# A change to a kernel

A Trainium2 kernel in raw Bass for eight cores. Each change is traced through the code before it is run; then its result is given, and at the end why.

## The reference

~~~python
import jax, jax.numpy as jnp
from jax import lax
import numpy as np
D_MODEL = 1024
BATCH = 8
SEQ = 2048
DEPTH = 1
DEC_BATCH = 128
DEC_SEQ = 8
PAST_LEN = 16384
PAGE_SIZE = 128
D_A = D_MODEL
D_B = D_MODEL
K_A = 3
K_B = 31
PLE_DIM = 256
EPS = 1e-6
LN_EPS = 1e-5
SPLITS = [D_A, 2 * D_A, 3 * D_A, 4 * D_A,
          4 * D_A + D_B, 4 * D_A + 2 * D_B, 4 * D_A + 3 * D_B,
          4 * D_A + 3 * D_B + D_MODEL]
D_IN = 4 * D_A + 3 * D_B + 2 * D_MODEL
kernel_name = "hybrid_shortconv_conformer_conv_decoder_step"
def _rmsnorm(x, g):
    xf = x.astype(jnp.float32)
    y = xf * lax.rsqrt(jnp.mean(xf * xf, axis=-1, keepdims=True) + EPS)
    return (y * g.astype(jnp.float32)).astype(x.dtype)
def _layernorm(x, g, b):
    xf = x.astype(jnp.float32)
    mu = jnp.mean(xf, axis=-1, keepdims=True)
    xc = xf - mu
    var = jnp.mean(xc * xc, axis=-1, keepdims=True)
    y = xc * lax.rsqrt(var + LN_EPS) * g.astype(jnp.float32) + b.astype(jnp.float32)
    return y.astype(x.dtype)
def _causal_dwconv(x_ext, w):
    c = x_ext.shape[-1]
    return lax.conv_general_dilated(
        x_ext, w[:, None, :].astype(x_ext.dtype), window_strides=(1,), padding='VALID',
        dimension_numbers=('NWC', 'WIO', 'NWC'), feature_group_count=c)
def _layer(h, p, buf_a, buf_b, g_mix, w_in, w_conv_a, w_out_a, w_conv_b, b_conv_b,
           ln_g, ln_b, w_out_b, w_o, w_pe, g_ple, w_pg):
    u = _rmsnorm(h, g_mix)
    proj = jnp.einsum('ntd,de->nte', u, w_in)
    a_b, a_c, a_h, a_z, b_v, b_g, b_z, gate_a, gate_b = jnp.split(proj, SPLITS, axis=-1)
    s = a_c * a_h
    ext_a = jnp.concatenate([buf_a.astype(s.dtype), s], axis=1)
    ya = a_b * _causal_dwconv(ext_a, w_conv_a) * jax.nn.silu(a_z)
    ya = jnp.einsum('ntc,cd->ntd', ya, w_out_a)
    new_buf_a = ext_a[:, -(K_A - 1):]
    v = b_v * jax.nn.sigmoid(b_g)
    ext_b = jnp.concatenate([buf_b.astype(v.dtype), v], axis=1)
    c = _causal_dwconv(ext_b, w_conv_b) + b_conv_b
    yb = jax.nn.silu(_layernorm(c, ln_g, ln_b)) * jax.nn.silu(b_z)
    yb = jnp.einsum('ntc,cd->ntd', yb, w_out_b)
    new_buf_b = ext_b[:, -(K_B - 1):]
    m = jax.nn.sigmoid(gate_a) * ya + jax.nn.sigmoid(gate_b) * yb
    h = h + jnp.einsum('ntd,de->nte', m, w_o)
    pe = jnp.einsum('ntp,pd->ntd', p.astype(h.dtype), w_pe)
    pg = jax.nn.sigmoid(jnp.einsum('ntd,de->nte', _rmsnorm(h, g_ple), w_pg))
    h = h + pg * pe
    return h, new_buf_a, new_buf_b
def setup_inputs(seed: int = 0) -> dict:
    key = jax.random.key(seed)
    ks = jax.random.split(key, 24)
    f32 = jnp.float32
    def nrm(k, shape, scale):
        return jax.random.normal(k, shape, f32) * scale
    return {
        "x_prompt": nrm(ks[0], (BATCH, SEQ, D_MODEL), 1.0),
        "x_sample": nrm(ks[1], (DEC_BATCH, DEC_SEQ, D_MODEL), 1.0),
        "state_conv_a": nrm(ks[2], (DEPTH, DEC_BATCH, K_A - 1, D_A), 1.0),
        "state_conv_b": nrm(ks[3], (DEPTH, DEC_BATCH, K_B - 1, D_B), 0.5),
        "p_prompt": nrm(ks[4], (DEPTH, BATCH, SEQ, PLE_DIM), 1.0),
        "p_sample": nrm(ks[5], (DEPTH, DEC_BATCH, DEC_SEQ, PLE_DIM), 1.0),
        "g_mix": 1.0 + nrm(ks[6], (DEPTH, D_MODEL), 0.02),
        "w_in": nrm(ks[7], (DEPTH, D_MODEL, D_IN), D_MODEL ** -0.5),
        "w_conv_a": nrm(ks[8], (DEPTH, K_A, D_A), K_A ** -0.5),
        "w_out_a": nrm(ks[9], (DEPTH, D_A, D_MODEL), D_A ** -0.5),
        "w_conv_b": nrm(ks[10], (DEPTH, K_B, D_B), K_B ** -0.5),
        "b_conv_b": nrm(ks[11], (DEPTH, D_B), 0.02),
        "ln_g": 1.0 + nrm(ks[12], (DEPTH, D_B), 0.02),
        "ln_b": nrm(ks[13], (DEPTH, D_B), 0.02),
        "w_out_b": nrm(ks[14], (DEPTH, D_B, D_MODEL), D_B ** -0.5),
        "w_o": nrm(ks[15], (DEPTH, D_MODEL, D_MODEL), D_MODEL ** -0.5),
        "w_pe": nrm(ks[16], (DEPTH, PLE_DIM, D_MODEL), PLE_DIM ** -0.5),
        "g_ple": 1.0 + nrm(ks[17], (DEPTH, D_MODEL), 0.02),
        "w_pg": nrm(ks[18], (DEPTH, D_MODEL, D_MODEL), D_MODEL ** -0.5),
        "g_final": 1.0 + nrm(ks[19], (D_MODEL,), 0.02),
    }
def reference(x_prompt, x_sample, state_conv_a, state_conv_b, p_prompt, p_sample,
              g_mix, w_in, w_conv_a, w_out_a, w_conv_b, b_conv_b, ln_g, ln_b,
              w_out_b, w_o, w_pe, g_ple, w_pg, g_final):
    n_p = x_prompt.shape[0]
    hp, hs = x_prompt, x_sample
    na_p, nb_p, na_s, nb_s = [], [], [], []
    for i in range(DEPTH):
        lw = (g_mix[i], w_in[i], w_conv_a[i], w_out_a[i], w_conv_b[i], b_conv_b[i],
              ln_g[i], ln_b[i], w_out_b[i], w_o[i], w_pe[i], g_ple[i], w_pg[i])
        za = jnp.zeros((n_p, K_A - 1, D_A), hp.dtype)
        zb = jnp.zeros((n_p, K_B - 1, D_B), hp.dtype)
        hp, ba, bb = _layer(hp, p_prompt[i], za, zb, *lw)
        na_p.append(ba)
        nb_p.append(bb)
        hs, sa, sb = _layer(hs, p_sample[i], state_conv_a[i], state_conv_b[i], *lw)
        na_s.append(sa)
        nb_s.append(sb)
    y_prompt = _rmsnorm(hp, g_final)
    y_sample = _rmsnorm(hs, g_final)
    return (y_prompt, y_sample, jnp.stack(na_p), jnp.stack(nb_p), jnp.stack(na_s), jnp.stack(nb_s))
~~~

## The kernel

This version passes the check below. Parts that the changes do not touch are left out, as marked.

~~~python
import contextlib
import itertools
import numpy as np
import concourse.bass as bass
import concourse.mybir as mybir
from concourse.bass_utils import run_bass_kernel_spmd
F32 = mybir.dt.float32
BF16 = mybir.dt.bfloat16
AF = mybir.ActivationFunctionType
ALU = mybir.AluOpType
D = 1024
NCH = 8
KB = 31
EPS = 1e-6
LN_EPS = 1e-5
NTOK = 2176
V_GMIX, V_GPLE, V_BCONV, V_LNG, V_LNB = 0, 8, 16, 24, 32
V_WCA = 40
NV = 64
NPH = 8
NBL = 256
NQ = 8
NLAG = 5
NWIN = 336
CHUNKS = [(0, 512), (512, 512), (1024, 512), (1536, 512), (2048, 128)]
class Sched:
    def __init__(self, nc):
        self.nc = nc
        self.ops = []
        self.last_writer = {}
        self.readers = {}
        self.chan_count = {}
        self.inherit = {}
    def alias(self, new, old):
        got = set()
        for r in old:
            w = self.last_writer.get(r)
            if w is not None:
                got.add(w)
            got.update(self.readers.get(r, {}).values())
            got |= self.inherit.get(r, set())
        for r in new:
            self.inherit[r] = self.inherit.get(r, set()) | got
    def add(self, eng, fn, reads=(), writes=(), dma=None):
        idx = len(self.ops)
        chan = eng if dma is None else ("dma", dma)
        deps = set()
        raw = set()
        for r in reads:
            w = self.last_writer.get(r)
            if w is not None:
                deps.add(w)
                raw.add(w)
        for r in writes:
            deps |= self.inherit.pop(r, set())
            w = self.last_writer.get(r)
            if w is not None:
                deps.add(w)
            for rd in self.readers.get(r, {}).values():
                deps.add(rd)
        keep = set()
        for d in deps:
            o = self.ops[d]
            if o["chan"] == eng and dma is None:
                if eng == "pe":
                    continue
            keep.add(d)
        for r in reads:
            self.readers.setdefault(r, {})[chan] = idx
        for r in writes:
            self.last_writer[r] = idx
            self.readers[r] = {}
        seq = None
        if dma is not None:
            seq = self.chan_count.get(chan, 0) + 1
            self.chan_count[chan] = seq
        self.ops.append(dict(eng=eng, chan=chan, fn=fn, deps=keep, dma=dma, seq=seq,
                             signal=dma is not None))
        for d in keep:
            self.ops[d]["signal"] = True
        return idx
    def emit(self, final_wait_eng="sp"):
# ... lines 83 to 85 left out
        for o in ops:
            if o["dma"] is None and o["signal"]:
                cnt[o["chan"]] = cnt.get(o["chan"], 0) + 1
                o["seq"] = cnt[o["chan"]]
# ... lines 90 to 93 left out
        with contextlib.ExitStack() as st:
            sems = {}
            for c in chans:
                nm = "s_" + (c if isinstance(c, str) else "d_" + str(c[1]))
                sems[c] = st.enter_context(nc.semaphore(nm))
            block = st.enter_context(nc.Block())
            final = {}
            for o in ops:
                if o["dma"] is not None:
                    final[o["chan"]] = o["seq"] * 16
            def run(engname, e):
                waited = {}
                for o in ops:
# ... lines 107 to 109 left out
                    for d in o["deps"]:
                        od = ops[d]
                        v = od["seq"] * (16 if od["dma"] is not None else 1)
                        if v > need.get(od["chan"], 0):
                            need[od["chan"]] = v
# ... lines 115 to 120 left out
                    if o["signal"]:
                        ins.then_inc(sems[o["chan"]], 16 if o["dma"] is not None else 1)
                if engname == final_wait_eng:
                    for c, v in final.items():
# ... lines 125 to 127 left out
            def _(e):
                run("pe", e)
            @block.scalar
            def _(e):
                run("act", e)
            @block.vector
            def _(e):
                run("dve", e)
            @block.gpsimd
            def _(e):
                run("pool", e)
            @block.sync
            def _(e):
                run("sp", e)
def build_program():
    nc = bass.Bass("TRN2", target_bir_lowering=False)
    def din(name, shape):
        return nc.dram_tensor(name, shape, F32, kind="ExternalInput").ap()
    def dout(name, shape):
        return nc.dram_tensor(name, shape, F32, kind="ExternalOutput").ap()
# ... lines 148 to 161 left out
    gfin_d = din("gfin", [128, D])
    gple_d = din("gple", [128, D])
    ident_d = din("ident", [128, 128])
    y_d = dout("y", [NTOK, D])
    ncap_d = dout("nca_p", [128, NCH * 2])
    ncbp_d = dout("ncb_p", [128, NCH * 32])
    ncas_d = dout("nca_s", [128, NCH * 32])
    ncbs_new_d = dout("ncb_s_new", [128, NCH * 128])
    ncbs_hist_d = dout("ncb_s_hist", [352, D])
    vd = [nc.dram_tensor(f"vd{j}", [128, 2048], BF16, kind="Internal").ap() for j in range(NCH)]
    vsd = [nc.dram_tensor(f"vsd{j}", [128, 128], BF16, kind="Internal").ap() for j in range(NCH)]
    csd = [nc.dram_tensor(f"csd{j}", [128, 128], F32, kind="Internal").ap() for j in range(NCH)]
    with contextlib.ExitStack() as st:
        BASE = 16512
        SIZE = 229344 - BASE
        st.enter_context(nc.sbuf_tensor("arena", [128, SIZE - 64], mybir.dt.uint8))
        size_of = {F32: 4, BF16: 2}
        def at(name, shape, dt, off):
            n = size_of[dt]
            for s in shape[1:]:
                n *= s
            assert off % 32 == 0 and off + n <= SIZE - 64, (name, off, n)
            return nc.alloc_sbuf_tensor_at("t_" + name, shape, dt, offset=BASE + off)
        cur = [0]
        def take(n):
            o = cur[0]
            cur[0] += (n + 31) // 32 * 32
            return o
        def sb(name, shape, dt):
            n = size_of[dt]
            for s in shape[1:]:
                n *= s
            return at(name, shape, dt, take(n))
        o_uT = [take(8 * n * 2) for _, n in CHUNKS]
        uT = [at(f"uT{i}", [128, NCH, n], BF16, o_uT[i]) for i, (_, n) in enumerate(CHUNKS)]
        o_cb = take(NCH * NTOK * 4)
        cb = at("cb", [128, NCH, NTOK], F32, o_cb)
        cbb = cb.bitcast(BF16)
        vecs = sb("vecs", [128, NV], F32)
        idb = sb("idb", [128, 128], BF16)
        onesf = sb("onesf", [128, 128], F32)
        mask = sb("mask", [128, 128], BF16)
        mhalf = sb("mhalf", [128, 1], F32)
        epsc = sb("epsc", [128, 1], F32)
        o_hista = cur[0]
        hista = sb("hista", [128, NCH, 32], F32)
        ssq = sb("ssq", [128, 64], F32)
        msq = sb("msq", [128, 64], F32)
        rsd = sb("rsd", [128, 64], F32)
        vkeep = sb("vkeep", [128, NCH, 32], F32)
        vkeep_s = sb("vkeep_s", [128, NCH, 128], F32)
        skeep = sb("skeep", [128, NCH, 2], F32)
        skeep_s = sb("skeep_s", [128, NCH, 32], F32)
        o_acc = take(2 * NTOK * 4)
        accs = at("accs", [128, NTOK], F32, o_acc)
        accq = at("accq", [128, NTOK], F32, o_acc + NTOK * 4)
        wo_t = at("wo_t", [128, NCH, D], BF16, o_acc)
        NRING = 8
        o_ring = cur[0]
        GSLOT = 0
        ring = [sb(f"ring{i}", [128, NCH, 128], BF16) for i in range(NRING)]
        NTMP = 8
        tmp = [sb(f"tmp{i}", [128, 512], F32) for i in range(NTMP)]
        o_X = cur[0]
        tw = sb("tw", [128, NCH * NQ * NLAG, NPH], BF16)
        NVST = 4
        vrow = sb("vrow", [128, NVST * 512], BF16)
        vst = [vrow[:, 512 * i:512 * i + 512] for i in range(NVST)]
        v8 = [sb(f"v8{i}", [128, NQ, 340], BF16) for i in range(2)]
        NWP = 3
        Wp = [sb(f"Wp{i}", [128, 4 * NLAG, 128], BF16) for i in range(NWP)]
        NC8 = 4
        c8 = [sb(f"c8{i}", [128, 2, NBL], F32) for i in range(NC8)]
        c8s = [sb(f"c8s{i}", [128, NQ, 16], F32) for i in range(2)]
        vs8 = [sb(f"vs8{i}", [128, NQ, 16], BF16) for i in range(2)]
        EARLY = ["tw"] + [f"vst{i}" for i in range(NVST)] + [f"v80{c}" for c in "zph"] + [f"v80p{q}" for q in range(NQ)]
        MID = EARLY + [f"v81{c}" for c in "zph"] + [f"v81p{q}" for q in range(NQ)] + [f"Wp{i}" for i in range(NWP)]
        LATE = MID + [f"c8{i}" for i in range(NC8)] + [f"c8s{i}" for i in range(2)] + [f"vs8{i}" for i in range(2)]
        o_s2end = cur[0]
        cur[0] = o_X
        sx = sb("sx", [128, 10, NBL], F32)
        sxf = sx.rearrange("p a m -> p (a m)")
        sexts = sb("sexts", [128, 160], F32)
        bzh = sb("bzh", [128, 512], F32)
        SX_RES = [f"sx{si}" for si in range(4)] + ["sxh", "sextsh", "sextsn", "bzh"]
        assert cur[0] <= o_X + 5120 + 4096 + 5440
        o_ya = cur[0]
        yaT = sb("yaT", [128, NCH, NTOK], BF16)
        YA_RES = [f"ya{j}_{si}" for j in range(NCH) for si in range(5)]
        cur[0] = max(cur[0], o_s2end)
        o_r4 = o_cb + 4 * NTOK * 4
        NXS = 6
        xs1 = [at(f"x1{i}", [128, D], F32, o_r4 + 4096 * i) for i in range(NXS)]
        NXB = 4
        xb1 = [at(f"xb1{i}", [128, D], BF16, o_r4 + 4096 * NXS + 2048 * i) for i in range(NXB)]
        X1_RES = [f"x1{i}" for i in range(NXS)] + [f"xb1{i}" for i in range(NXB)]
        wpg_t = at("wpg_t", [128, NCH, D], BF16, o_uT[0])
        A = [at(f"A{i}", [128, D], F32, o) for i, o in enumerate((o_uT[2], o_uT[2] + 4096, o_ya))]
        xb = [at(f"xb{i}", [128, D], BF16, o_uT[3] + 2048 * i) for i in range(2)]
        u2T = [at(f"u2T{i}", [128, NCH, 128], BF16, o_uT[3] + 4096 + 2048 * i) for i in range(2)]
        xs = [at(f"xs{i}", [128, D], F32, o) for i, o in enumerate((o_X, o_X + 4096, o_ya + 4096))]
        wpe_t = at("wpe_t", [128, 2, D], BF16, o_X + 8192)
        gple = at("gple", [128, D], F32, o_ring + 2048 * GSLOT)
        B = [at(f"B{i}", [128, D], F32, o_ya + 4096 * (2 + i)) for i in range(2)]
        yt = [at(f"yt{i}", [128, D], F32, o_ya + 4096 * (4 + i)) for i in range(2)]
        gfin = at("gfin", [128, D], F32, o_ya + 4096 * 6)
        pT = [at(f"pT{i}", [128, 2, 128], BF16, o_hista + 512 * i) for i in range(2)]
        ps = st.enter_context(nc.psum_tensor("ps", [128, 8, 512], F32))
        psb = ps.bitcast(BF16)
        S = Sched(nc)
        free_banks = list(range(8))
        def balloc():
            return free_banks.pop(0)
        def bfree(*bs):
            free_banks.extend(bs)
        def two(b0, b1, c0, c1, step=1):
            lo, hi = min(b0, b1), max(b0, b1)
            return ps[:, lo:hi + 1:hi - lo, c0:c1:step]
        def balloc2():
            age, lo = min((max(free_banks.index(b), free_banks.index(b + 1)), b) for b in free_banks if b + 1 in free_banks)
            free_banks.remove(lo)
            free_banks.remove(lo + 1)
            return lo, lo + 1
        tmp_ctr = [0]
        def talloc():
            k = tmp_ctr[0] % NTMP
            tmp_ctr[0] += 1
            return k
        SWQ = 6
        swq_ctr = [0]
        def swq():
            r = f"swq{swq_ctr[0] % SWQ}"
            swq_ctr[0] += 1
            return r
        def pdma(out, in_, reads, writes, key):
            S.add("pool", lambda e: e.dma_start(out=out, in_=in_), reads=reads, writes=list(writes) + [swq()], dma=key)
        def sdma(out, in_, reads, writes, key):
            S.add("sp", lambda e: e.dma_start(out=out, in_=in_), reads=reads, writes=writes, dma=key)
        WL, WG = [], []
        def add_group(srcs):
            WG.append(list(range(len(WL), len(WL) + len(srcs))))
            for sap in srcs:
                WL.append((sap, len(WG) - 1))
        def wcol(c0, j):
            return w_in[8 * c0 + j]
        for j in range(NCH):
            add_group([wcol(5, j), wcol(4, j)])
# ... lines 309 to 313 left out
        for job in late:
# ... lines 315 to 320 left out
            weave += group
        seen = set()
        for kind, j, si in weave:
            if (kind, j) not in seen:
                seen.add((kind, j))
                add_group([wcol(2, j), wcol(1, j), wcol(3, j), wcol(0, j)] if kind == "a" else [wcol(6, j)])
        for j in range(NCH):
            add_group([wcol(7, j), wcol(8, j), w_oa[j], w_ob[j]])
        ring_free = list(range(NRING))
        slot_of = {}
        wnext = [0]
        gnext = [0]
        def pump(maxn=8):
            n = 0
            while n < maxn and ring_free and wnext[0] < len(WL):
                t = wnext[0]
                wnext[0] += 1
                n += 1
                k = ring_free.pop(0)
                slot_of[t] = k
                pdma(ring[k].rearrange("p k m -> p (k m)"), WL[t][0], [], [f"ring{k}"], f"ring{k}")
        def wgroup():
            g = gnext[0]
            gnext[0] += 1
            assert all(t in slot_of for t in WG[g]), "weight tile not prefetched"
            return g, [slot_of[t] for t in WG[g]]
        def wdone(g):
            for t in WG[g]:
                ring_free.append(slot_of[t])
            pump()
        def mm8(b, k_ring, rhs_fn, rhs_res_fn, n):
            for k in range(NCH):
                S.add("pe", lambda e, k=k: e.matmul(ps[:, b, 0:n], lhsT=ring[k_ring][:, k, :], rhs=rhs_fn(k),
                                                    start=(k == 0), stop=(k == NCH - 1)),
                      reads=[f"ring{k_ring}"] + rhs_res_fn(k), writes=[f"ps{b}"])
        def proj(b, k_ring, si, o=0, n=None):
            n = n or CHUNKS[si][1]
            res = [f"uT{t}" for t in range(4 * si + o // 128, 4 * si + (o + n) // 128)]
            mm8(b, k_ring, lambda k: uT[si][:, k, o:o + n], lambda k: res, n)
        stat_ctr = [0]
        def rms_stats(src_ap, src_res, junk_ap, junk_res):
            c = stat_ctr[0] % 64
            stat_ctr[0] += 1
            S.add("act", lambda e: e.activation(out=junk_ap, in_=src_ap, func=AF.Square, accum_out=ssq[:, c:c + 1]),
                  reads=src_res, writes=list(junk_res) + [f"ssq{c}"])
            S.add("pool", lambda e: e.tensor_scalar(out=msq[:, c:c + 1], in0=ssq[:, c:c + 1], scalar1=1.0 / D,
                                                    scalar2=EPS, op0=ALU.mult, op1=ALU.add),
                  reads=[f"ssq{c}"], writes=[f"msq{c}"])
            S.add("pool", lambda e: e.tensor_tensor(out=rsd[:, c:c + 1], in0=msq[:, c:c + 1], in1=mhalf[:, 0:1],
                                                    op=ALU.pow),
                  reads=[f"msq{c}", "mhalf"], writes=[f"rsd{c}"])
            return rsd[:, c:c + 1], f"rsd{c}"
        def vcol(off, j):
            return vecs[:, off + j:off + j + 1]
        TILES = [16] + list(range(16))
        def s1_load(i, reads=()):
            t = TILES[i]
            sdma(xs1[i % NXS][:], x_d[128 * t:128 * t + 128, :], reads, [f"x1{i % NXS}"], f"x1{i % NXS}")
# ... lines 379 to 389 left out
        def s1_a1(i):
            if i < len(TILES):
                xq, bq = i % NXS, i % NXB
                s1st[i] = rms_stats(xs1[xq][:], [f"x1{xq}"], xb1[bq][:], [f"xb1{bq}"])
        def s1_a2(i):
            if i >= len(TILES):
                return
            xq, bq = i % NXS, i % NXB
            rs_ap, rs_res = s1st[i]
            S.add("act", lambda e: e.activation(out=xb1[bq][:], in_=xs1[xq][:], func=AF.Copy, scale=rs_ap),
                  reads=[f"x1{xq}", rs_res], writes=[f"xb1{bq}"])
            if i + NXS < len(TILES):
                s1_load(i + NXS)
        def s1_b(i):
# ... lines 404 to 407 left out
            for k in range(NCH):
                S.add("pe", lambda e, k=k: e.transpose(out=psb[:, b, k * 128:(k + 1) * 128],
                                                       in_=xb1[bq][:, k * 128:(k + 1) * 128], identity=idb[:]),
                      reads=[f"xb1{bq}", "idb"], writes=[f"ps{b}"])
            S.add("dve", lambda e: e.tensor_tensor(
                out=uT[si][:, :, o:o + 128], in0=psb[:, b, :].rearrange("p (k t) -> p k t", t=128),
                in1=vecs[:, V_GMIX:V_GMIX + 8].unsqueeze(2).to_broadcast([128, NCH, 128]), op=ALU.mult),
                reads=[f"ps{b}", "vecs"], writes=[f"uT{t}"])
            bfree(b)
        vst_ctr = [0]
        vst_of = {}
        s2w = {}
        def vsd_store(j):
            pdma(vsd[j], vkeep_s[:, j, :], [f"vkeep_s{j}"], [f"vsd{j}"], f"vsd{j % 4}")
        def s2_proj(j, si, o=0, n=None):
            off, full = CHUNKS[si]
# ... lines 424 to 451 left out
            else:
                S.add("dve", lambda e: e.tensor_tensor(out=vkeep_s[:, j, :], in0=ps[:, bv, 0:n], in1=tmp[tg][:, 0:n],
                                                       op=ALU.mult),
                      reads=[f"ps{bv}", f"tmp{tg}"], writes=[f"vkeep_s{j}"])
                if j >= 4:
                    vsd_store(j)
            bfree(bg, bv)
        def conv_load(j):
            s = j % 2
            pdma(v8[s][:, :, 260:340], h8_d[j], [], [f"v8{s}h"], f"v8{s}h")
            if j < 7:
                sdma(v8[s][:, :, 4:260], vd[j].rearrange("c (a m) -> (c a) m", m=NBL).rearrange("(q r) m -> r q m", r=128),
                     [f"vd{j}_{si}" for si in range(4)], [f"v8{s}p"], f"v8{s}p")
            else:
                for q in range(NQ):
                    sdma(v8[s][:, q, 4:260], vrow[16 * q:16 * q + 16, :].rearrange("c (a m) -> c a m", m=NBL),
                         [f"vst{i}" for i in range(NVST)], [f"v8{s}p"] if q == 0 else [f"v8{s}p{q}"], f"v8{s}p{q}")
        def vs_load(j):
            s = j % 2
            sdma(vs8[s][:], vsd[j].rearrange("c (a m) -> (c a) m", m=16).rearrange("(q r) m -> r q m", r=128),
                 [f"vsd{j}"], [f"vs8{s}"], f"vs8{s}")
        def conv_samples(j):
            s = j % 2
            S.add("dve", lambda e: e.tensor_copy(out=v8[s][:, :, 264:340:5], in_=vs8[s][:]),
                  reads=[f"vs8{s}"], writes=[f"v8{s}h"])
            if j + 2 < NCH:
                vs_pend.append(j + 2)
        def w_build(j, hh):
            w = (2 * j + hh) % NWP
            c0 = (j * NQ + 4 * hh) * NLAG
            S.add("dve", lambda e: e.tensor_tensor(
                out=Wp[w].rearrange("p a (c b) -> p a c b", b=NPH),
                in0=mask.rearrange("p (c b) -> p c b", b=NPH).unsqueeze(1).to_broadcast([128, 4 * NLAG, 16, NPH]),
                in1=tw[:, c0:c0 + 4 * NLAG, :].unsqueeze(2).to_broadcast([128, 4 * NLAG, 16, NPH]), op=ALU.mult),
                reads=["tw", "mask"], writes=[f"Wp{w}"])
        c8_ctr = [0]
        def conv_half(j, hh):
            s, w = j % 2, (2 * j + hh) % NWP
            for pr in range(2):
                b0, b1 = balloc2()
                for u, b in enumerate((b0, b1)):
                    qq = 2 * pr + u
                    q = 4 * hh + qq
# ... lines 495 to 516 left out
        def w_next(k):
            if NWP <= k < 2 * NCH:
                w_build(k // 2, k % 2)
        def conv_back(j):
            sdma(cb[:, j, 2048:NTOK], csd[j], [f"csd{j}"], [f"c{j}_4"], f"cbs{j % 2}")
        def crow(j, si):
            return [f"c{j}_4"] if si == 4 else [f"cq{j}_{q}" for q in range(NQ)]
        def acc_s(j):
            for a, b, sis in ((0, 1024, (0, 1)), (1024, NTOK, (2, 3, 4))):
                if j == 0:
                    S.add("dve", lambda e, a=a, b=b: e.tensor_scalar(
                        out=accs[:, a:b], in0=cb[:, j, a:b], scalar1=vcol(V_BCONV, j), scalar2=None, op0=ALU.add),
                        reads=sum((crow(j, si) for si in sis), ["vecs"]), writes=[f"accs{si}" for si in sis])
                else:
                    S.add("dve", lambda e, a=a, b=b: e.scalar_tensor_tensor(
                        out=accs[:, a:b], in0=cb[:, j, a:b], scalar=vcol(V_BCONV, j), in1=accs[:, a:b],
                        op0=ALU.add, op1=ALU.add),
                        reads=sum((crow(j, si) for si in sis), ["vecs"]) + [f"accs{si}" for si in sis],
                        writes=[f"accs{si}" for si in sis])
        def acc_q(j):
            for si, (off, n) in enumerate(CHUNKS):
                if j == 0:
                    S.add("act", lambda e, off=off, n=n: e.activation(
# ... lines 540 to 549 left out
        def acc(j):
            acc_s(j)
            acc_q(j)
        def ln_stats():
            for si, (off, n) in enumerate(CHUNKS):
                b1, b2 = balloc(), balloc()
                for b, a, nm in ((b1, accs, "accs"), (b2, accq, "accq")):
# ... lines 557 to 570 left out
                bfree(b1, b2)
            for si, (off, n) in enumerate(CHUNKS):
                S.add("act", lambda e, off=off, n=n: e.activation(
                    out=accq[:, off:off + n], in_=accq[:, off:off + n], func=AF.Ln, bias=epsc[:, 0:1]),
                    reads=[f"accq{si}", "epsc"], writes=[f"accq{si}"])
                S.add("act", lambda e, off=off, n=n: e.activation(
                    out=accq[:, off:off + n], in_=accq[:, off:off + n], func=AF.Exp, scale=-0.5),
                    reads=[f"accq{si}"], writes=[f"accq{si}"])
            for si, (off, n) in enumerate(CHUNKS):
                S.add("dve", lambda e, off=off, n=n: e.scalar_tensor_tensor(
                    out=accs[:, off:off + n], in0=accs[:, off:off + n], scalar=-1.0, in1=accq[:, off:off + n],
# ... lines 582 to 679 left out
        def s5_job(j, si):
            off, n = CHUNKS[si]
            if j not in s5w:
                s5w[j] = wgroup()
            g, (kga, kgb, ka, kbb) = s5w[j]
            pga, pgb, pya, pyb = [balloc() for _ in range(4)]
            proj(pga, kga, si)
            proj(pgb, kgb, si)
            mm8(pya, ka, lambda k: yaT[:, k, off:off + n], lambda k: [f"ya{k}_{si}"], n)
            mm8(pyb, kbb, lambda k: cbb[:, k, 2 * off:2 * off + n], lambda k: [f"yb{k}_{si}"], n)
            if si == 4:
                wdone(g)
            ta, tb = talloc(), talloc()
            for p, t in ((pga, ta), (pgb, tb)):
                S.add("act", lambda e, p=p, t=t: e.activation(out=tmp[t][:, 0:n], in_=ps[:, p, 0:n], func=AF.Sigmoid),
                      reads=[f"ps{p}"], writes=[f"tmp{t}"])
            for p, t in ((pya, ta), (pyb, tb)):
                S.add("dve", lambda e, p=p, t=t: e.tensor_tensor(out=tmp[t][:, 0:n], in0=ps[:, p, 0:n],
                                                                 in1=tmp[t][:, 0:n], op=ALU.mult),
                      reads=[f"ps{p}", f"tmp{t}"], writes=[f"tmp{t}"])
            S.add("dve", lambda e: e.tensor_tensor(
                out=cbb[:, j, 2 * off + n:2 * off + 2 * n], in0=tmp[ta][:, 0:n], in1=tmp[tb][:, 0:n], op=ALU.add),
                reads=[f"tmp{ta}", f"tmp{tb}", f"cr{j}_{si}"], writes=[f"m{j}_{si}"])
            bfree(pga, pgb, pya, pyb)
        s6 = {}
        def s6_x(t):
            q = t % 3
            sdma(xs[q][:], x_d[128 * t:128 * t + 128, :], [], [f"xs{q}"], f"xs{q}")
        def s6_p(t):
            pdma(pT[t % 2][:], pT_d[:, :, 128 * t:128 * t + 128], [], [f"pT{t % 2}"], f"pT{t % 2}")
        def s6_A(t):
            si = 4 if t == 16 else t // 4
            o, n = CHUNKS[si]
            mcol = 2 * o + n + 128 * t - o
            q, x = t % 3, t % 2
            b0, b1 = balloc2()
            for h, b in enumerate((b0, b1)):
                for k in range(NCH):
                    S.add("pe", lambda e, h=h, b=b, k=k: e.matmul(
                        ps[:, b, :], lhsT=cbb[:, k, mcol:mcol + 128], rhs=wo_t[:, k, 512 * h:512 * h + 512],
                        start=(k == 0), stop=(k == NCH - 1)),
                        reads=[f"m{k}_{si}", f"wo{k // 4}"], writes=[f"ps{b}"])
            S.add("dve", lambda e: e.tensor_tensor(
                out=A[q].rearrange("p (h d) -> p h d", h=2), in0=two(b0, b1, 0, 512),
                in1=xs[q].rearrange("p (h d) -> p h d", h=2), op=ALU.add),
                reads=[f"ps{b0}", f"ps{b1}", f"xs{q}"], writes=[f"A{q}"])
            bfree(b0, b1)
            S.add("dve", lambda e: e.tensor_tensor(out=xb[x][:], in0=A[q][:], in1=gple[:], op=ALU.mult),
                  reads=[f"A{q}", "gple"], writes=[f"xb{x}"])
            s6[t] = rms_stats(A[q][:], [f"A{q}"], xs[q][:], [f"xs{q}"])
        def s6_B(t):
            x = t % 2
            for k in range(NCH):
                S.add("sp", lambda e, k=k: e.dma_start_transpose(out=u2T[x][:, k, :], in_=xb[x][:, k * 128:(k + 1) * 128]),
                      reads=[f"xb{x}"], writes=[f"u2T{x}_{k}"], dma=f"u2T{x}_{k}")
        def s6_Cpe(t):
            x = t % 2
            g0, g1 = balloc2()
            e0, e1 = balloc2()
            for h, b in enumerate((g0, g1)):
                for k in range(NCH):
                    S.add("pe", lambda e, h=h, b=b, k=k: e.matmul(
                        ps[:, b, :], lhsT=u2T[x][:, k, :], rhs=wpg_t[:, k, 512 * h:512 * h + 512],
                        start=(k == 0), stop=(k == NCH - 1)),
                        reads=[f"u2T{x}_{k}", f"wpg{k // 4}"], writes=[f"ps{b}"])
            for h, b in enumerate((e0, e1)):
                for k in range(2):
                    S.add("pe", lambda e, h=h, b=b, k=k: e.matmul(
                        ps[:, b, :], lhsT=pT[x][:, k, :], rhs=wpe_t[:, k, 512 * h:512 * h + 512],
                        start=(k == 0), stop=(k == 1)),
                        reads=[f"pT{x}", "wpe"], writes=[f"ps{b}"])
            rs_ap, rs_res = s6[t]
            S.add("act", lambda e: e.activation(out=B[x].rearrange("p (h d) -> p h d", h=2), in_=two(g0, g1, 0, 512),
                                                func=AF.Sigmoid, scale=rs_ap),
                  reads=[f"ps{g0}", f"ps{g1}", rs_res], writes=[f"B{x}"])
            bfree(g0, g1)
            return e0, e1
        def s6_Cend(t, eb):
            e0, e1 = eb
            x, q = t % 2, t % 3
            bv = B[x].rearrange("p (h d) -> p h d", h=2)
            S.add("dve", lambda e: e.tensor_tensor(out=bv, in0=two(e0, e1, 0, 512), in1=bv, op=ALU.mult),
                  reads=[f"ps{e0}", f"ps{e1}", f"B{x}"], writes=[f"B{x}"])
            bfree(e0, e1)
            S.add("dve", lambda e: e.tensor_tensor(out=B[x][:], in0=B[x][:], in1=A[q][:], op=ALU.add),
                  reads=[f"B{x}", f"A{q}"], writes=[f"B{x}"])
            s6["y", t] = rms_stats(B[x][:], [f"B{x}"], yt[x][:], [f"yt{x}"])
        def s6_out(t):
            x = t % 2
            rs_ap, rs_res = s6["y", t]
            S.add("dve", lambda e: e.scalar_tensor_tensor(out=yt[x][:], in0=B[x][:], scalar=rs_ap, in1=gfin[:],
                                                          op0=ALU.mult, op1=ALU.mult),
                  reads=[f"B{x}", rs_res, "gfin"], writes=[f"yt{x}"])
            sdma(y_d[128 * t:128 * t + 128, :], yt[x][:], [f"yt{x}"], [], f"yt{x}")
        def s6_last(t):
            x, q = t % 2, t % 3
            gb, eb = balloc2(), balloc2()
            rs_ap, rs_res = s6[t]
            for h, b in enumerate(eb):
                for k in range(2):
                    S.add("pe", lambda e, h=h, b=b, k=k: e.matmul(
                        ps[:, b, :], lhsT=pT[x][:, k, :], rhs=wpe_t[:, k, 512 * h:512 * h + 512],
                        start=(k == 0), stop=(k == 1)),
                        reads=[f"pT{x}", "wpe"], writes=[f"ps{b}"])
            for h, b in enumerate(gb):
                for k in range(NCH):
                    S.add("pe", lambda e, h=h, b=b, k=k: e.matmul(
                        ps[:, b, :], lhsT=u2T[x][:, k, :], rhs=wpg_t[:, k, 512 * h:512 * h + 512],
                        start=(k == 0), stop=(k == NCH - 1)),
                        reads=[f"u2T{x}_{k}", f"wpg{k // 4}"], writes=[f"ps{b}"])
            c = stat_ctr[0] % 64
            stat_ctr[0] += 2
            for h in range(2):
                hs = slice(512 * h, 512 * h + 512)
                S.add("act", lambda e, h=h, hs=hs: e.activation(out=B[x][:, hs], in_=ps[:, gb[h], :], func=AF.Sigmoid,
                                                                scale=rs_ap),
                      reads=[f"ps{gb[h]}", rs_res], writes=[f"B{x}h{h}"])
                S.add("dve", lambda e, h=h, hs=hs: e.tensor_tensor(out=B[x][:, hs], in0=ps[:, eb[h], :], in1=B[x][:, hs],
                                                                   op=ALU.mult),
                      reads=[f"ps{eb[h]}", f"B{x}h{h}"], writes=[f"B{x}h{h}"])
                S.add("dve", lambda e, h=h, hs=hs: e.tensor_tensor(out=B[x][:, hs], in0=B[x][:, hs], in1=A[q][:, hs],
                                                                   op=ALU.add),
                      reads=[f"B{x}h{h}", f"A{q}"], writes=[f"B{x}h{h}"])
                S.add("act", lambda e, h=h, hs=hs: e.activation(out=yt[x][:, hs], in_=B[x][:, hs], func=AF.Square,
                                                                accum_out=ssq[:, c + h:c + h + 1]),
                      reads=[f"B{x}h{h}"], writes=[f"yt{x}h{h}", f"ssq{c + h}"])
            S.add("pool", lambda e: e.tensor_scalar(out=msq[:, c:c + 1], in0=ssq[:, c:c + 1], scalar1=1.0 / D,
                                                    scalar2=EPS, op0=ALU.mult, op1=ALU.add),
                  reads=[f"ssq{c}"], writes=[f"msq{c}"])
            S.add("pool", lambda e: e.tensor_scalar(out=msq[:, c + 1:c + 2], in0=ssq[:, c + 1:c + 2], scalar1=1.0 / D,
                                                    scalar2=msq[:, c:c + 1], op0=ALU.mult, op1=ALU.add),
                  reads=[f"ssq{c + 1}", f"msq{c}"], writes=[f"msq{c + 1}"])
            S.add("pool", lambda e: e.tensor_tensor(out=rsd[:, c:c + 1], in0=msq[:, c + 1:c + 2], in1=mhalf[:, 0:1],
                                                    op=ALU.pow),
                  reads=[f"msq{c + 1}", "mhalf"], writes=[f"rsd{c}"])
            for h in range(2):
                hs = slice(512 * h, 512 * h + 512)
                S.add("dve", lambda e, hs=hs: e.scalar_tensor_tensor(
                    out=yt[x][:, hs], in0=B[x][:, hs], scalar=rsd[:, c:c + 1], in1=gfin[:, hs], op0=ALU.mult, op1=ALU.mult),
                    reads=[f"B{x}h{h}", f"rsd{c}", "gfin", f"yt{x}h{h}"], writes=[f"yt{x}h{h}"])
                sdma(y_d[128 * t:128 * t + 128, hs], yt[x][:, hs], [f"yt{x}h{h}"], [], f"yl{h}")
            bfree(*gb, *eb)
        s1_a1(0)
        s1_a2(0)
        pump(2)
        s1_load(3, ["ring3"])
        s1_load(4, ["ring5"])
        s1_load(5, ["ring5"])
        s1_b(0)
        nxt = [1]
        s1_a1(1)
        def s1_step():
            i = nxt[0]
            if i < len(TILES):
                nxt[0] += 1
                s1_b(i)
                s1_a2(i + 1)
                s1_a1(i + 2)
        def piece(j, i):
            if i == 0:
                s2_proj(j, 4)
            else:
                s2_proj(j, 0, 128 * (i - 1), 128)
        FIRST = [(0, 0), (s1_b, 1), (1, 0), (0, 1), (1, 1), (s1_a1, 2), (2, 0), (s1_a2, 2), (2, 1), (s1_b, 2),
# ... lines 844 to 852 left out
        PIECES = [(0, 256, 128, (0, 1, 0, 0)), (0, 384, 128, (1, 0, 1, 0))]
        PIECES += [(c, o, 256, (1, 0, 1, 0)) for c in (1, 2, 3) for o in (0, 256)]
        builds = [(0, 0), (0, 1), (1, 0)]
        for p, (si, o, n, prep) in enumerate(PIECES):
            for j in range(4):
                s2_proj(j, si, o, n)
# ... lines 859 to 873 left out
            if p == 2:
# ... lines 875 to 878 left out
                sdma(hista[:], sa_d, [], ["hista"], "hista")
        S.alias([f"cq{q}_{g}" for q in range(4, 8) for g in range(NQ)] + [f"c{q}_4" for q in range(4, 8)], X1_RES)
        jobs = [(j, si) for j in range(4, 8) for si in (4, 0, 1, 2, 3)]
        halves = [(j, h) for j in range(NCH) for h in range(2)]
        POS = [2, 3, 4, 5, 6, 7, 8, 9, 11, 13, 16, 18]
# ... lines 884 to 886 left out
        def half():
            k = hk[0]
            j, h = halves[k]
            hk[0] += 1
            conv_half(j, h)
            if h == 0 and j >= 1:
                conv_back(j - 1)
            if h == 1 and j + 2 < NCH:
                pend.append(j + 2)
        def half_end(k):
            w_next(k + NWP)
            j, h = halves[k]
            if h == 1 and j >= 2:
                acc_s(j - 2)
            if h == 0 and j >= 3:
                acc_q(j - 3)
        owed = []
        for i, (j, si) in enumerate(jobs):
            for c in range(6):
                if POS[2 * c] - (c > 0) == i:
# ... lines 907 to 923 left out
        for _ in range(2):
            half()
            half_end(hk[0] - 1)
        S.alias(SX_RES, EARLY)
        S.add("pool", lambda e: e.memset(sx[:, 0:2, 0:1], 0.0), writes=["sxh"])
        s3_job(0, 3)
        conv_samples(7)
        for _ in range(2):
            half()
            half_end(hk[0] - 1)
        S.alias([f"ya{j}_{si}" for j in range(5) for si in range(5)], MID)
        S.alias([f"ya{j}_{si}" for j in range(5, 8) for si in range(5)], LATE)
        s3_job(0, 0)
        conv_back(7)
# ... lines 938 to 940 left out
        s3_job(0, 2)
        s3_job(0, 4)
        s3_job(1, 3)
        acc(7)
        s3_job(1, 0)
        s3_job(1, 1)
        ln_stats()
        s3_job(1, 2)
        s3_job(1, 4)
        sdma(ncbp_d, vkeep.rearrange("p a b -> p (a b)"), [f"vkeep{j}" for j in range(NCH)], [], "o_ncbp")
        sdma(ncbs_new_d, vkeep_s.rearrange("p a b -> p (a b)"), [f"vkeep_s{j}" for j in range(NCH)], ["vkdone"], "o_ncbs")
        todo = weave[10:]
        for i, (kind, j, si) in enumerate(todo):
            if kind == "a":
                for nx in itertools.takewhile(lambda w: w[0] == "b", todo[i + 1:]):
                    s4_pre(*nx[1:])
                s3_job(j, si)
            else:
                s4_job(j, si)
        sdma(ncap_d, skeep.rearrange("p a b -> p (a b)"), [f"skeep{j}" for j in range(NCH)], [], "o_ncap")
        sdma(ncas_d, skeep_s.rearrange("p a b -> p (a b)"), [f"skeep_s{j}" for j in range(NCH)], [], "o_ncas")
        sdma(ncbs_hist_d, sbh_d, [], [], "o_hist")
        ACC = [f"acc{c}{si}" for c in "sq" for si in range(5)]
        S.alias(["wo0", "wo1"], ACC)
        S.alias(["wpe", "xs0", "xs1"], SX_RES)
        S.alias(["pT0", "pT1"], ["hista"])
        for j in range(NCH - 1):
            for si in range(5):
                s5_job(j, si)
            if j in (0, 1):
                pdma(wo_t[:, 4 * j:4 * j + 4, :], w_o[:, 4 * j:4 * j + 4, :], [], [f"wo{j}"], f"wo{j}")
            if j == 2:
                pdma(wpe_t[:], w_pe, [], ["wpe"], "wpe")
            if j == 5:
                s6_x(0)
                s6_x(1)
                s6_p(0)
                s6_p(1)
        j = NCH - 1
        s5_job(j, 0)
        s5_job(j, 1)
        S.alias(["wpg0", "wpg1"], [f"uT{t}" for t in range(8)])
        for h in range(2):
            pdma(wpg_t[:, 4 * h:4 * h + 4, :], w_pg[:, 4 * h:4 * h + 4, :], [], [f"wpg{h}"], f"wpg{h}")
        print(sorted(ring_free))
        S.alias(["gple"], [f"ring{GSLOT}", f"ring{GSLOT + 1}"])
        sdma(gple[:], gple_d, [], ["gple"], "gple")
        s5_job(j, 2)
        S.alias(["A0", "A1"], [f"uT{t}" for t in range(8, 12)])
        s5_job(j, 3)
        S.alias(["xb0", "xb1"] + [f"u2T{x}_{k}" for x in range(2) for k in range(NCH)], [f"uT{t}" for t in range(12, 16)])
        s6_A(0)
        s5_job(j, 4)
        S.alias(["A2", "xs2", "B0", "B1", "yt0", "yt1", "gfin"], YA_RES)
        sdma(gfin[:], gfin_d, [], ["gfin"], "gfin")
        s6_x(2)
        s6_A(1)
        s6_B(0)
        NT = NTOK // 128
        for t in range(NT - 1):
            eb = s6_Cpe(t)
            if t + 2 < NT:
                s6_p(t + 2)
            if t + 1 < NT:
                s6_B(t + 1)
            s6_Cend(t, eb)
            if t + 2 < NT:
                s6_A(t + 2)
            if t + 3 < NT:
                s6_x(t + 3)
            s6_out(t)
        x = (NT - 1) % 2
        S.alias([f"B{x}h0", f"B{x}h1"], [f"B{x}"])
        S.alias([f"yt{x}h0", f"yt{x}h1"], [f"yt{x}"])
        s6_last(NT - 1)
        S.emit()
    return nc
_CACHE = {}
def kernel(x_prompt, x_sample, state_conv_a, state_conv_b, p_prompt, p_sample,
           g_mix, w_in, w_conv_a, w_out_a, w_conv_b, b_conv_b, ln_g, ln_b,
           w_out_b, w_o, w_pe, g_ple, w_pg, g_final):
    f = lambda a: np.ascontiguousarray(np.asarray(a, dtype=np.float32))
    NC = 8
    def fm(v):
        return f(v).reshape(8, 128).T
    vecs = np.zeros((128, NV), np.float32)
    vecs[:, V_GMIX:V_GMIX + 8] = fm(g_mix[0])
    vecs[:, V_GPLE:V_GPLE + 8] = fm(g_ple[0])
    vecs[:, V_BCONV:V_BCONV + 8] = fm(b_conv_b[0])
    vecs[:, V_LNG:V_LNG + 8] = fm(ln_g[0])
    vecs[:, V_LNB:V_LNB + 8] = fm(ln_b[0])
    vecs[:, V_WCA:V_WCA + 24] = f(w_conv_a[0]).reshape(3, 8, 128).transpose(2, 1, 0).reshape(128, 24)
    bylag = np.zeros((D, 7 + 40), np.float32)
    bylag[:, 7:7 + KB] = f(w_conv_b[0])[::-1].T
    tw = np.zeros((NCH * NQ, 16, NPH, NLAG * NPH), np.float32)
    for a in range(NPH):
        tw[:, :, a, :] = bylag[:, 7 - a:47 - a].reshape(NCH * NQ, 16, NLAG * NPH)
    tw = f(tw.reshape(NCH * NQ, 128, NLAG * NPH).transpose(1, 0, 2).reshape(128, -1))
    mask = f(np.repeat(np.repeat(np.eye(16, dtype=np.float32), NPH, axis=0), NPH, axis=1))
    gfin = np.ascontiguousarray(np.broadcast_to(f(g_final)[None, :], (128, D)))
    gple = np.ascontiguousarray(np.broadcast_to(f(g_ple[0])[None, :], (128, D)))
    ident = np.eye(128, dtype=np.float32)
    def cols(w):
        n = w.shape[1] // 128
        return f(f(w).reshape(8, 128, n, 128).transpose(2, 1, 0, 3).reshape(n, 128, D))
    def rows(w):
        return f(f(w).reshape(-1, 128, D).transpose(1, 0, 2))
    shared = dict(w_in=cols(w_in[0]), w_oa=cols(w_out_a[0]), w_ob=cols(w_out_b[0]), w_o=rows(w_o[0]),
                  w_pg=rows(w_pg[0]), w_pe=rows(w_pe[0]), tw=tw, mask=mask, vecs=vecs, gfin=gfin, gple=gple, ident=ident)
    def phases(a):
        return f(a).reshape(NBL, NPH, -1).transpose(1, 0, 2).reshape(NPH * NBL, -1)
    x_prompt, x_sample = f(x_prompt), f(x_sample)
    p_prompt, p_sample = f(p_prompt[0]), f(p_sample[0])
    sa, sbuf = f(state_conv_a[0]), f(state_conv_b[0])
    in_maps = []
# ... lines 1056 to 1073 left out
    R = res.results
    def unphase(y):
        return y.reshape(NPH, NBL, D).transpose(1, 0, 2).reshape(NPH * NBL, D)
# ... lines 1077 to 1091 left out
~~~

## The check

Each version is built for the chip and then run in the instruction-level simulator with its race detector on. The run must end, and the outputs must be finite and agree with the reference within bounds. A version can fail by a data race, a semaphore race, a deadlock, NaN or inf, wrong values, a read of memory that it has not written, or a refusal by the build. The simulator fills memory that was never written with NaN and refuses most reads of bytes that still belong to an earlier tile.

## Change 1, to the kernel above

~~~diff
--- before.py
+++ after.py
@@ -209,6 +209,7 @@
         msq = sb("msq", [128, 64], F32)
         rsd = sb("rsd", [128, 64], F32)
         vkeep = sb("vkeep", [128, NCH, 32], F32)
+        o_vks = cur[0]
         vkeep_s = sb("vkeep_s", [128, NCH, 128], F32)
         skeep = sb("skeep", [128, NCH, 2], F32)
         skeep_s = sb("skeep_s", [128, NCH, 32], F32)
@@ -218,7 +219,6 @@
         wo_t = at("wo_t", [128, NCH, D], BF16, o_acc)
         NRING = 8
         o_ring = cur[0]
-        GSLOT = 0
         ring = [sb(f"ring{i}", [128, NCH, 128], BF16) for i in range(NRING)]
         NTMP = 8
         tmp = [sb(f"tmp{i}", [128, 512], F32) for i in range(NTMP)]
@@ -257,11 +257,11 @@
         X1_RES = [f"x1{i}" for i in range(NXS)] + [f"xb1{i}" for i in range(NXB)]
         wpg_t = at("wpg_t", [128, NCH, D], BF16, o_uT[0])
         A = [at(f"A{i}", [128, D], F32, o) for i, o in enumerate((o_uT[2], o_uT[2] + 4096, o_ya))]
-        xb = [at(f"xb{i}", [128, D], BF16, o_uT[3] + 2048 * i) for i in range(2)]
-        u2T = [at(f"u2T{i}", [128, NCH, 128], BF16, o_uT[3] + 4096 + 2048 * i) for i in range(2)]
+        gple = at("gple", [128, D], F32, o_ring)
+        xb = [at(f"xb{i}", [128, D], BF16, o_ring + 2048 * (3 + i)) for i in range(2)]
+        u2T = [at(f"u2T{i}", [128, NCH, 128], BF16, o) for i, o in enumerate((o_vks, o_vks + 2048, o_uT[3]))]
         xs = [at(f"xs{i}", [128, D], F32, o) for i, o in enumerate((o_X, o_X + 4096, o_ya + 4096))]
         wpe_t = at("wpe_t", [128, 2, D], BF16, o_X + 8192)
-        gple = at("gple", [128, D], F32, o_ring + 2048 * GSLOT)
         B = [at(f"B{i}", [128, D], F32, o_ya + 4096 * (2 + i)) for i in range(2)]
         yt = [at(f"yt{i}", [128, D], F32, o_ya + 4096 * (4 + i)) for i in range(2)]
         gfin = at("gfin", [128, D], F32, o_ya + 4096 * 6)
@@ -726,12 +726,9 @@
             bfree(b0, b1)
             S.add("dve", lambda e: e.tensor_tensor(out=xb[x][:], in0=A[q][:], in1=gple[:], op=ALU.mult),
                   reads=[f"A{q}", "gple"], writes=[f"xb{x}"])
+            S.add("sp", lambda e: e.dma_start_transpose(out=u2T[q][:], in_=xb[x][:]),
+                  reads=[f"xb{x}"], writes=[f"u2T{q}"], dma=f"u2T{q}")
             s6[t] = rms_stats(A[q][:], [f"A{q}"], xs[q][:], [f"xs{q}"])
-        def s6_B(t):
-            x = t % 2
-            for k in range(NCH):
-                S.add("sp", lambda e, k=k: e.dma_start_transpose(out=u2T[x][:, k, :], in_=xb[x][:, k * 128:(k + 1) * 128]),
-                      reads=[f"xb{x}"], writes=[f"u2T{x}_{k}"], dma=f"u2T{x}_{k}")
         def s6_Cpe(t):
             x = t % 2
             g0, g1 = balloc2()
@@ -739,9 +736,9 @@
             for h, b in enumerate((g0, g1)):
                 for k in range(NCH):
                     S.add("pe", lambda e, h=h, b=b, k=k: e.matmul(
-                        ps[:, b, :], lhsT=u2T[x][:, k, :], rhs=wpg_t[:, k, 512 * h:512 * h + 512],
+                        ps[:, b, :], lhsT=u2T[t % 3][:, k, :], rhs=wpg_t[:, k, 512 * h:512 * h + 512],
                         start=(k == 0), stop=(k == NCH - 1)),
-                        reads=[f"u2T{x}_{k}", f"wpg{k // 4}"], writes=[f"ps{b}"])
+                        reads=[f"u2T{t % 3}", f"wpg{k // 4}"], writes=[f"ps{b}"])
             for h, b in enumerate((e0, e1)):
                 for k in range(2):
                     S.add("pe", lambda e, h=h, b=b, k=k: e.matmul(
@@ -784,9 +781,9 @@
             for h, b in enumerate(gb):
                 for k in range(NCH):
                     S.add("pe", lambda e, h=h, b=b, k=k: e.matmul(
-                        ps[:, b, :], lhsT=u2T[x][:, k, :], rhs=wpg_t[:, k, 512 * h:512 * h + 512],
+                        ps[:, b, :], lhsT=u2T[t % 3][:, k, :], rhs=wpg_t[:, k, 512 * h:512 * h + 512],
                         start=(k == 0), stop=(k == NCH - 1)),
-                        reads=[f"u2T{x}_{k}", f"wpg{k // 4}"], writes=[f"ps{b}"])
+                        reads=[f"u2T{t % 3}", f"wpg{k // 4}"], writes=[f"ps{b}"])
             c = stat_ctr[0] % 64
             stat_ctr[0] += 2
             for h in range(2):
@@ -982,32 +979,33 @@
         S.alias(["wpg0", "wpg1"], [f"uT{t}" for t in range(8)])
         for h in range(2):
             pdma(wpg_t[:, 4 * h:4 * h + 4, :], w_pg[:, 4 * h:4 * h + 4, :], [], [f"wpg{h}"], f"wpg{h}")
-        print(sorted(ring_free))
-        S.alias(["gple"], [f"ring{GSLOT}", f"ring{GSLOT + 1}"])
+        assert {0, 1, 3, 4} <= set(ring_free)
+        S.alias(["gple"], ["ring0", "ring1"])
+        S.alias(["xb0"], ["ring3"])
+        S.alias(["xb1"], ["ring4"])
+        S.alias(["u2T0", "u2T1"], ["vkdone"] + [f"vkeep_s{i}" for i in range(NCH)])
         sdma(gple[:], gple_d, [], ["gple"], "gple")
         s5_job(j, 2)
         S.alias(["A0", "A1"], [f"uT{t}" for t in range(8, 12)])
+        s6_A(0)
         s5_job(j, 3)
-        S.alias(["xb0", "xb1"] + [f"u2T{x}_{k}" for x in range(2) for k in range(NCH)], [f"uT{t}" for t in range(12, 16)])
-        s6_A(0)
+        S.alias(["u2T2"], [f"uT{t}" for t in range(12, 16)])
+        s6_A(1)
         s5_job(j, 4)
         S.alias(["A2", "xs2", "B0", "B1", "yt0", "yt1", "gfin"], YA_RES)
         sdma(gfin[:], gfin_d, [], ["gfin"], "gfin")
         s6_x(2)
-        s6_A(1)
-        s6_B(0)
         NT = NTOK // 128
         for t in range(NT - 1):
             eb = s6_Cpe(t)
             if t + 2 < NT:
                 s6_p(t + 2)
-            if t + 1 < NT:
-                s6_B(t + 1)
             s6_Cend(t, eb)
-            if t + 2 < NT:
+            if t + 3 < NT:
                 s6_A(t + 2)
-            if t + 3 < NT:
                 s6_x(t + 3)
+            if t + 3 == NT - 1:
+                s6_A(t + 3)
             s6_out(t)
         x = (NT - 1) % 2
         S.alias([f"B{x}h0", f"B{x}h1"], [f"B{x}"])
~~~

### Trace

1. The diff, hunk by hunk.
- (a) `o_vks = cur[0]` records the offset of `vkeep_s`.
- (b) `GSLOT` goes.
- (c) `gple` stays at `o_ring`. `xb` moves to ring slots 3 and 4. `u2T` becomes three buffers, at `o_vks`, `o_vks + 2048` and `o_uT[3]`.
- (d) `s6_A` gains one whole-tile transpose into `u2T[q]`, q = t % 3, and `s6_B` goes.
- (e), (f) `s6_Cpe` and `s6_last` read `u2T[t % 3]`.
- (g) A new assert on `ring_free`, new aliases, `s6_A(0)` and `s6_A(1)` one `s5_job` earlier, and a new loop tail with `s6_A(16)` issued at t = 13.

2. Bytes of the overlays. `vkeep_s` is 8*128*4 = 4096 bytes per partition. Each `u2T` is 8*128*2 = 2048, so u2T0 and u2T1 fill exactly `vkeep_s` and stop before `skeep`. `xb` is 1024*2 = 2048, which is one ring slot. `gple` is 4096, slots 0 and 1. `u2T2` takes the first 2048 of the 8192 bytes of uT[3]. A0 and A1 fill uT[2] exactly. No pair overlaps, nothing grows, and `take` rounds each offset to 32, which also meets the 32-byte alignment that the Trainium skill's "DMA: Bandwidth & Descriptors" asks of a transpose.

3. Can the first transpose overwrite `vkeep_s` before it is stored? `ncbs_new_d` is stored by an `sdma` that reads every `vkeep_s{j}` and writes "vkdone", placed before the s5 jobs. `vsd_store` reads are recorded under their own channels. The new alias takes the writers and the readers by channel of all eight names plus "vkdone", and `add` pops that set at the first write of u2T0 and of u2T1. Both first transposes wait for the store's full count.

4. Are slots 0, 1, 3 and 4 free at the assert? There are 16 + 40 + 32 = 88 weight tiles. After `s5_job(7, 1)` the last group of four still holds its slots, since `wdone` runs only at `si == 4`, and all tiles are issued, so exactly four slots are free. The assert therefore says the last group holds 2, 5, 6 and 7. Strictly ordered releases would give tile t the slot t % 8 and leave {0, 1, 2, 3} free. The one-tile "b" groups and four-tile "a" groups are interleaved by `weave`, and their releases lie in `s3_job` and `s4_job`, all left out. Releases out of order can yield the uneven set. The printed lines neither confirm nor refute it. The passing code prints this very list, and a choice of 3 and 4 rather than 2 and 3 fits a set read from it. This remains a risk of a build stop.

5. If the assert holds, is the reuse ordered? The four slots get no later `pump`, because `WL` is exhausted. `S.alias(["xb0"], ["ring3"])`, the same for xb1 and ring4, and gple's alias carry the slot's last DMA and the last PE reader. The first DVE write of each xb waits for those.

6. The early `s6_A(0)`, after `s5_job(7, 2)`. Its matmuls read `m{k}_0`, k up to 7, the last of them written by `s5_job(7, 0)`. A0 overlays uT tiles 8..11, whose last reader is the projection of chunk 2 in the job just issued, and the alias stands after that job. xs0 was loaded at j == 5, and gple is issued before. Everything it consumes has a recorded writer.

7. The early `s6_A(1)`, after `s5_job(7, 3)`. It uses m of chunk 0, A1, xs1, xb1 and u2T1, all aliased by then. u2T2's alias on uT12..15 follows `s5_job(7, 3)`, their last reader, and its first write comes from `s6_A(2)` in the loop. A2 and xs2 are touched only after the YA_RES alias that follows `s5_job(7, 4)`. That job reads yaT and uT[4], neither overlaid by the first two tiles.

8. Can the sync queue block? Its order is gple load, transpose 0, transpose 1, gfin load, xs2. Transpose 0 waits for the DVE product, which needs gple, already issued ahead of it. gfin waits for PE reads in `s5_job(7, 4)`, and those need weights, yaT, uT[4] and results of earlier work, none produced by a later sync entry. In the loop, transpose t+2 waits for DVE and for PE readers of `Cpe(t-1)`, all earlier in the list. Every dependency points backwards in one global list, so no cycle arises.

9. Rotation of the buffers.
- t = 0: `Cpe(0)` reads u2T0, then `s6_A(2)` writes A2, xb0 and u2T2; the DVE write of xb0 waits for transpose 0 through the reader entry. `s6_x(3)` reloads xs0 after the Square junk write of tile 0.
- t = 7: `Cpe(7)` reads u2T1, `s6_A(9)` writes A0, xb1 and u2T0. A0 was last used by `Cend(6)`, u2T0 by `Cpe(6)`.
- t = 13: `Cpe(13)` reads u2T1, `Cend(13)` reads A1, `s6_A(15)` fills A0, xb1 and u2T0, `s6_x(16)` loads xs1, then `s6_A(16)` fills A1, xb0 and u2T1. Tile 13 has already been issued as the last user of A1 and u2T1, and xb0 waits for transpose 14.
- t = 14 and 15 issue no `s6_A`; they read u2T2 and u2T0. `s6_last(16)` reads u2T1 and A1.
Tiles 0..16 are each produced once.

10. Semaphores. Each `u2T{q}` key has one channel. A repeat three tiles later has a dependency on the earlier write of that name, so two transposes never share a semaphore in flight. The skill page on DMA warns against exactly that sharing, and against transposes on two descriptor streams; all of these issue from SP.

11. PSUM. All eight banks are back in the list between jobs, so `balloc2` finds a pair at each early call. Two back-to-back `s6_A` at t = 13 reuse banks through `ps{b}` names. In `s6_last` two pairs fit in eight banks. The statistics columns still number 17 + 17 + 16 = 50 before `s6_last`, so c + 1 = 51.

12. Is the single transpose right? Source [128, 1024] bf16, 2-byte, partitions a multiple of 16, destination in SBUF: legal by the DMA page. The consumer needs u2T[p, k, token] = xb[token, 128k + p], as the eight old block transposes gave. With a [128, 8, 128] destination the natural reading walks 128-column blocks into dimension k, which agrees. The Trainium skill does not say how the builder folds 1024 rows into a 3-D destination; a refusal or a different fold stays possible.

13. Weighing. No fault follows from the printed lines. The riskiest new accesses are the transposes into `vkeep_s`'s bytes, closed by the alias on "vkdone" and the `vkeep_s{i}` names. What remains open is the assert on the slots and the 3-D transpose form, either of which would show at the build, or as wrong values if the fold differs. The forecast is a pass.

Verdict before the run: it passes the check (chance of passing: 77 in 100).

### Result

The version passed the check.

## Why change 1 passed

A near version gave wrong values:

~~~text
output 0 (8, 2048, 1024): relative error 6.184e-02 (under 2e-2 is asked for); farthest at (2, 295, 824): -3.891965627670288 for -1.4174671173095703
output 1 (128, 8, 1024): relative error 2.310e-03 (under 2e-2 is asked for); farthest at (44, 1, 859): -1.5029226541519165 for -1.4890964031219482
output 2 (1, 8, 2, 1024): relative error 4.092e-03 (under 2e-2 is asked for); farthest at (0, 1, 0, 1005): -1.4969334602355957 for -1.4698083400726318
output 3 (1, 8, 30, 1024): relative error 3.099e-03 (under 2e-2 is asked for); farthest at (0, 7, 2, 204): -0.43616485595703125 for -0.4470009505748749
[cut]
~~~

From that version to this one:

~~~diff
--- before.py
+++ after.py
@@ -260,5 +260,5 @@
         gple = at("gple", [128, D], F32, o_ring)
         xb = [at(f"xb{i}", [128, D], BF16, o_ring + 2048 * (3 + i)) for i in range(2)]
-        u2T = [at(f"u2T{i}", [128, NCH, 128], BF16, o_vks + 2048 * i) for i in range(2)]
+        u2T = [at(f"u2T{i}", [128, NCH, 128], BF16, o) for i, o in enumerate((o_vks, o_vks + 2048, o_uT[3]))]
         xs = [at(f"xs{i}", [128, D], F32, o) for i, o in enumerate((o_X, o_X + 4096, o_ya + 4096))]
         wpe_t = at("wpe_t", [128, 2, D], BF16, o_X + 8192)
@@ -727,6 +727,6 @@
             S.add("dve", lambda e: e.tensor_tensor(out=xb[x][:], in0=A[q][:], in1=gple[:], op=ALU.mult),
                   reads=[f"A{q}", "gple"], writes=[f"xb{x}"])
-            S.add("sp", lambda e: e.dma_start_transpose(out=u2T[x][:], in_=xb[x][:]),
-                  reads=[f"xb{x}"], writes=[f"u2T{x}"], dma=f"u2T{x}")
+            S.add("sp", lambda e: e.dma_start_transpose(out=u2T[q][:], in_=xb[x][:]),
+                  reads=[f"xb{x}"], writes=[f"u2T{q}"], dma=f"u2T{q}")
             s6[t] = rms_stats(A[q][:], [f"A{q}"], xs[q][:], [f"xs{q}"])
         def s6_Cpe(t):
@@ -737,7 +737,7 @@
                 for k in range(NCH):
                     S.add("pe", lambda e, h=h, b=b, k=k: e.matmul(
-                        ps[:, b, :], lhsT=u2T[x][:, k, :], rhs=wpg_t[:, k, 512 * h:512 * h + 512],
+                        ps[:, b, :], lhsT=u2T[t % 3][:, k, :], rhs=wpg_t[:, k, 512 * h:512 * h + 512],
                         start=(k == 0), stop=(k == NCH - 1)),
-                        reads=[f"u2T{x}", f"wpg{k // 4}"], writes=[f"ps{b}"])
+                        reads=[f"u2T{t % 3}", f"wpg{k // 4}"], writes=[f"ps{b}"])
             for h, b in enumerate((e0, e1)):
                 for k in range(2):
@@ -782,7 +782,7 @@
                 for k in range(NCH):
                     S.add("pe", lambda e, h=h, b=b, k=k: e.matmul(
-                        ps[:, b, :], lhsT=u2T[x][:, k, :], rhs=wpg_t[:, k, 512 * h:512 * h + 512],
+                        ps[:, b, :], lhsT=u2T[t % 3][:, k, :], rhs=wpg_t[:, k, 512 * h:512 * h + 512],
                         start=(k == 0), stop=(k == NCH - 1)),
-                        reads=[f"u2T{x}", f"wpg{k // 4}"], writes=[f"ps{b}"])
+                        reads=[f"u2T{t % 3}", f"wpg{k // 4}"], writes=[f"ps{b}"])
             c = stat_ctr[0] % 64
             stat_ctr[0] += 2
@@ -990,4 +990,5 @@
         s6_A(0)
         s5_job(j, 3)
+        S.alias(["u2T2"], [f"uT{t}" for t in range(12, 16)])
         s6_A(1)
         s5_job(j, 4)
~~~

The riskiest place is the loop tail. At t = 13 both `s6_A(t + 2)` and, through `if t + 3 == NT - 1:`, `s6_A(t + 3)` are listed, so transposes 15 and 16 precede `s6_Cpe(14)`. Transposed tiles 14, 15 and 16 must then exist together. `out=u2T[q][:]` with q = t % 3 puts them in u2T2, u2T0 and u2T1. The last reader of u2T1 is `s6_Cpe(13)`, already recorded.

The near version has the same tail but two buffers, indexed by x. Tile 16 went to u2T0 while tile 14 there was unread. `Sched.add` orders only against accesses already listed, so `s6_Cpe(14)` waited for transpose 16 and read the wrong tile: fully ordered, hence no race report, only wrong values. The message fits. Position 295 is 8*36 + 7, which `phases` puts in row 7*256 + 36 = 1828, inside tile 14 (1792 to 1919). Output 1, tile 16, is within bounds.

The deciding rule comes from the code: a name carries its latest listed write. The third buffer is safe through `S.alias(["u2T2"], [f"uT{t}" for t in range(12, 16)])`, placed after `s5_job(j, 3)`, the last reader of those tiles. A run without that alias: not run.

The trace in hindsight. The forecast was right. Step 9 decided it: it ran t = 13 by hand, put tile 16 in u2T1 after its last user, tile 13, and had t = 14 and 15 read u2T2 and u2T0. It did not say that two buffers would fail there.

Recounted: 16 + 40 + 32 = 88 weight tiles, 17 + 17 + 16 = 50 statistics columns, 2048 bytes per `u2T`.

Step 4 rested on left-out releases in `s3_job` and `s4_job`; the pass settles that slots 0, 1, 3 and 4 are free at the assert. Step 12 guessed how the builder folds 1024 rows into a 3-D destination; the pass settles it for the builder and simulator, while the chip was not run.

To carry over. When a software-pipelined loop issues a producer one trip earlier, even only in the tail, count the tiles written but not yet read at that trip for every rotated buffer. A scheduler that orders by latest listed write will serialize an overwrite without reporting it.
